# A change to a kernel

A Trainium2 kernel in Tile. Each change is traced through the code before it is run; then its result is given, and at the end why.

## The reference

~~~python
import numpy as np
def setup_inputs():
    batch, seq, dim = 16, 1024, 512
    return {
        "x": np.random.randn(batch, seq, dim).astype(np.float32),
    }
def reference(x: np.ndarray) -> np.ndarray:
    temp = 0.5
    x_scaled = x / temp
    x_max = np.max(x_scaled, axis=-1, keepdims=True)
    exp_x = np.exp(x_scaled - x_max)
    return (exp_x / np.sum(exp_x, axis=-1, keepdims=True)).astype(np.float32)
import numpy as _np_drawn
_drawn = setup_inputs
def setup_inputs():
    _np_drawn.random.seed(32153532)
    return _drawn()
~~~

## The kernel

This version passes the check below.

~~~python
from contextlib import ExitStack
import concourse.bass as bass
import concourse.tile as tile
from concourse import bass_utils, mybir
from concourse._compat import with_exitstack
@with_exitstack
def kernel_body(
    ctx: ExitStack,
    tc: tile.TileContext,
    x: bass.AP,
    out: bass.AP,
):
    nc = tc.nc
    fp32 = mybir.dt.float32
    P = nc.NUM_PARTITIONS
    AX = mybir.AxisListType.X
    EXP = mybir.ActivationFunctionType.Exp
    COPY = mybir.ActivationFunctionType.Copy
    MAX = mybir.AluOpType.max
    D = x.shape[-1]
    xf = x.flatten_outer_dims()
    of = out.flatten_outer_dims()
    N = xf.shape[0]
    G = 16
    C = N // (P * G)
    assert C * P * G == N
    xr = xf.rearrange("(c p g) d -> c p g d", p=P, g=G)
    outr = of.rearrange("(c p g) d -> c p g d", p=P, g=G)
    WHOLE = [(0, G)]
    LOADS = [[(0, 4), (4, G)]] + [WHOLE] * 7
    BLOCKS = [[(0, 4), (4, 8), (8, G)]] + [WHOLE] * 6 + [[(0, 8), (8, G)]]
    STORES = [[(0, 8), (8, G)]] + [WHOLE] * 7
    BMAX = 16
    BUFS = 6
    data = ctx.enter_context(tc.tile_pool(name="data", bufs=BUFS))
    stats = ctx.enter_context(tc.tile_pool(name="stats", bufs=6))
    ctx.enter_context(tc.manual_schedule())
    warm = stats.tile([P, 1], fp32, name="warm", bufs=1)
    nc.vector.memset(warm, 0.0)
    nc.scalar.activation(out=warm, in_=warm, func=EXP)
    chunks = {}
    blocks = [(c, lo, hi) for c in range(C) for lo, hi in BLOCKS[c]]
    n = len(blocks)
    biases, sums, recips = {}, {}, {}
    def load(c):
        if c < BUFS:
            chunks[c] = data.tile([P, G, D], fp32, name="xt")
        else:
            chunks[c] = chunks[c - BUFS]
        xt = chunks[c]
        for lo, hi in LOADS[c]:
            nc.sync.dma_start(out=xt[:, lo:hi, :], in_=xr[c][:, lo:hi, :])
    def shift(i):
        c, lo, hi = blocks[i]
        if c not in chunks:
            load(c)
        b = hi - lo
        negmax = stats.tile([P, BMAX], fp32, name="negmax")
        nc.vector.tensor_reduce(
            negmax[:, 0:b], chunks[c][:, lo:hi, :], axis=AX, op=MAX, negate=True
        )
        biases[i] = stats.tile([P, BMAX], fp32, name="bias")
        nc.vector.tensor_scalar_mul(biases[i][:, 0:b], negmax[:, 0:b], 2.0)
    def exponentials(i):
        c, lo, hi = blocks[i]
        sums[i] = stats.tile([P, BMAX], fp32, name="sums")
        for g in range(hi - lo):
            row = chunks[c][:, lo + g, :]
            nc.scalar.activation(
                out=row,
                in_=row,
                func=EXP,
                bias=biases[i][:, g : g + 1],
                scale=2.0,
                accum_out=sums[i][:, g : g + 1],
            )
    def scale_vector(i):
        c, lo, hi = blocks[i]
        b = hi - lo
        k = b - b // 8
        recips[i] = stats.tile([P, BMAX], fp32, name="recip")
        nc.vector.reciprocal(recips[i][:, 0:b], sums[i][:, 0:b])
        rows = chunks[c][:, lo : lo + k, :]
        nc.vector.tensor_mul(
            rows, rows, recips[i][:, 0:k].unsqueeze(2).broadcast_to((P, k, D))
        )
    def scale_scalar(i):
        c, lo, hi = blocks[i]
        b = hi - lo
        for g in range(b - b // 8, b):
            row = chunks[c][:, lo + g, :]
            nc.scalar.activation(
                out=row, in_=row, func=COPY, scale=recips[i][:, g : g + 1]
            )
    def store(i):
        c, _, end = blocks[i]
        if end < G:
            return
        for lo, hi in STORES[c]:
            nc.scalar.dma_start(
                out=outr[c][:, lo:hi, :], in_=chunks[c][:, lo:hi, :]
            )
    shift(0)
    shift(1)
    exponentials(0)
    for i in range(n):
        if i + 1 < n:
            exponentials(i + 1)
        scale_vector(i)
        scale_scalar(i)
        if i + 2 < n:
            shift(i + 2)
        store(i)
_INS = ['x']
_OUTS = [((16, 1024, 512), 'float32')]
def kernel(**inputs):
    import numpy as _np
    import concourse.bacc as _bacc
    import concourse.tile as _tile
    from concourse import mybir as _mybir
    from concourse.bass_utils import run_bass_kernel_spmd as _run
    nc = _bacc.Bacc("TRN2", target_bir_lowering=False, num_devices=1)
    arrays, args = {}, []
    for name in _INS:
        a = _np.ascontiguousarray(inputs[name])
        if a.dtype.kind in "iu":
            a = a.astype(_np.int64)
        arrays[f"in_{name}_dram"] = a
        args.append(nc.dram_tensor(f"in_{name}_dram", a.shape, _mybir.dt.from_np(a.dtype), kind="ExternalInput").ap())
    for i, (shape, dtype) in enumerate(_OUTS):
        dt = _mybir.dt.from_np(_np.dtype(dtype))
        args.append(nc.dram_tensor(f"out_{i}_dram", shape, dt, kind="ExternalOutput").ap())
    with _tile.TileContext(nc) as tc:
        kernel_body(tc, *args)
    r = _run(nc, [arrays], core_ids=[0])
    got = tuple(r.results[0][f"out_{i}_dram"] for i in range(len(_OUTS)))
    return got[0]
~~~

## The check

Each version is built for the chip and then run in the instruction-level simulator with its race detector on. The run must end, and the outputs must be finite and agree with the reference within bounds. A version can fail by a data race, a semaphore race, a deadlock, NaN or inf, wrong values, a read of memory that it has not written, or a refusal by the build. The simulator fills memory that was never written with NaN and refuses most reads of bytes that still belong to an earlier tile. Tile gives a tile its slot at its first write; tiles of one tag take their slots in the order in which the code first writes them, while other ready work may be reordered; a deadlock over slots is found when the kernel is built. The race detector takes semaphore waits and drains, with what follows from them, as order. Queue order serves between TensorE's matmuls and transposes, except in the row-tile case below; on another engine it does not order a compute instruction's write after an earlier compute instruction's read, whatever the distance. It also counts as data races, when nothing orders them, two engines on one PSUM bank and 32-partition quadrant, reads included; two matmuls from different row tiles of one tiling mode into one bank and quadrant; and two Pool instructions in which different Q7 cores both read or both write the same 16 partitions, the cores being counted from each operand's start partition. A wait on an engine's compute instruction covers its earlier compute instructions. Most reads of SBUF or PSUM bytes last written under another tensor's name are refused, padding included.

## Change 1, to the kernel above

~~~diff
--- before.py
+++ after.py
@@ -24,82 +24,111 @@
     G = 16
     C = N // (P * G)
     assert C * P * G == N
+    BUFS = 6
     xr = xf.rearrange("(c p g) d -> c p g d", p=P, g=G)
     outr = of.rearrange("(c p g) d -> c p g d", p=P, g=G)
     WHOLE = [(0, G)]
-    LOADS = [[(0, 4), (4, G)]] + [WHOLE] * 7
-    BLOCKS = [[(0, 4), (4, 8), (8, G)]] + [WHOLE] * 6 + [[(0, 8), (8, G)]]
-    STORES = [[(0, 8), (8, G)]] + [WHOLE] * 7
-    BMAX = 16
-    BUFS = 6
-    data = ctx.enter_context(tc.tile_pool(name="data", bufs=BUFS))
-    stats = ctx.enter_context(tc.tile_pool(name="stats", bufs=6))
-    ctx.enter_context(tc.manual_schedule())
-    warm = stats.tile([P, 1], fp32, name="warm", bufs=1)
-    nc.vector.memset(warm, 0.0)
-    nc.scalar.activation(out=warm, in_=warm, func=EXP)
-    chunks = {}
+    LOADS = [[(0, 4), (4, G)]] + [WHOLE] * (C - 1)
+    BLOCKS = [[(0, 4), (4, 8), (8, G)]] + [WHOLE] * (C - 2) + [[(0, 8), (8, G)]]
     blocks = [(c, lo, hi) for c in range(C) for lo, hi in BLOCKS[c]]
     n = len(blocks)
-    biases, sums, recips = {}, {}, {}
+    pool = ctx.enter_context(tc.tile_pool(name="data", bufs=1))
+    data = pool.tile([P, BUFS, G, D], fp32, name="xt")
+    negmax = pool.tile([P, C, G], fp32, name="negmax")
+    bias = pool.tile([P, C, G], fp32, name="bias")
+    sums = pool.tile([P, C, G], fp32, name="sums")
+    recip = pool.tile([P, C, G], fp32, name="recip")
+    warm = pool.tile([P, 1], fp32, name="warm")
+    ctx.enter_context(tc.tile_critical(no_gpsimd_drain=True))
+    vector_done = tc.alloc_semaphore("vector_done")
+    scalar_done = tc.alloc_semaphore("scalar_done")
+    vectors, scalars = [0], [0]
+    def vector(instruction):
+        instruction.then_inc(vector_done, 1)
+        vectors[0] += 1
+        return vectors[0]
+    def scalar(instruction, times=1):
+        instruction.then_inc(scalar_done, 1)
+        scalars[0] += times
+        return scalars[0]
+    def rows(c, lo, hi):
+        return data[:, c % BUFS, lo:hi, :]
+    loaded, stored = {}, {}
     def load(c):
-        if c < BUFS:
-            chunks[c] = data.tile([P, G, D], fp32, name="xt")
-        else:
-            chunks[c] = chunks[c - BUFS]
-        xt = chunks[c]
         for lo, hi in LOADS[c]:
-            nc.sync.dma_start(out=xt[:, lo:hi, :], in_=xr[c][:, lo:hi, :])
+            loaded[c, hi] = tc.alloc_semaphore(f"loaded_{c}_{hi}")
+            nc.sync.dma_start(out=rows(c, lo, hi), in_=xr[c][:, lo:hi, :]).then_inc(
+                loaded[c, hi], 16
+            )
+    for c in range(C):
+        stored[c] = tc.alloc_semaphore(f"stored_{c}")
+        if c >= BUFS:
+            nc.sync.wait_ge(stored[c - BUFS], 16)
+        load(c)
+    warmed = vector(nc.vector.memset(warm, 0.0))
+    nc.scalar.wait_ge(vector_done, warmed)
+    scalar(nc.scalar.activation(out=warm, in_=warm, func=EXP))
+    shifted, summed, inverted, scaled = {}, {}, {}, {}
+    arrived = set()
     def shift(i):
         c, lo, hi = blocks[i]
-        if c not in chunks:
-            load(c)
-        b = hi - lo
-        negmax = stats.tile([P, BMAX], fp32, name="negmax")
-        nc.vector.tensor_reduce(
-            negmax[:, 0:b], chunks[c][:, lo:hi, :], axis=AX, op=MAX, negate=True
+        end = min(e for k, e in loaded if k == c and e >= hi)
+        if (c, end) not in arrived:
+            nc.vector.wait_ge(loaded[c, end], 16)
+            arrived.add((c, end))
+        done = vector(
+            nc.vector.tensor_reduce(
+                negmax[:, c, lo:hi], rows(c, lo, hi), axis=AX, op=MAX, negate=True
+            )
         )
-        biases[i] = stats.tile([P, BMAX], fp32, name="bias")
-        nc.vector.tensor_scalar_mul(biases[i][:, 0:b], negmax[:, 0:b], 2.0)
+        nc.vector.wait_ge(vector_done, done)
+        shifted[i] = vector(
+            nc.vector.tensor_scalar_mul(bias[:, c, lo:hi], negmax[:, c, lo:hi], 2.0)
+        )
+    def exponential(c, g, row):
+        return nc.scalar.activation(
+            out=row,
+            in_=row,
+            func=EXP,
+            bias=bias[:, c, g],
+            scale=2.0,
+            accum_out=sums[:, c, g],
+        )
     def exponentials(i):
         c, lo, hi = blocks[i]
-        sums[i] = stats.tile([P, BMAX], fp32, name="sums")
-        for g in range(hi - lo):
-            row = chunks[c][:, lo + g, :]
-            nc.scalar.activation(
-                out=row,
-                in_=row,
-                func=EXP,
-                bias=biases[i][:, g : g + 1],
-                scale=2.0,
-                accum_out=sums[i][:, g : g + 1],
-            )
+        nc.scalar.wait_ge(vector_done, shifted[i])
+        with nc.scalar.Fori(lo, hi) as g:
+            g = bass.ds(g, 1)
+            row = data[:, c % BUFS, g, :]
+            summed[i] = scalar(exponential(c, g, row), hi - lo)
     def scale_vector(i):
         c, lo, hi = blocks[i]
-        b = hi - lo
-        k = b - b // 8
-        recips[i] = stats.tile([P, BMAX], fp32, name="recip")
-        nc.vector.reciprocal(recips[i][:, 0:b], sums[i][:, 0:b])
-        rows = chunks[c][:, lo : lo + k, :]
-        nc.vector.tensor_mul(
-            rows, rows, recips[i][:, 0:k].unsqueeze(2).broadcast_to((P, k, D))
-        )
+        k = hi - lo - (hi - lo) // 8
+        nc.vector.wait_ge(scalar_done, summed[i])
+        inverted[i] = vector(nc.vector.reciprocal(recip[:, c, lo:hi], sums[:, c, lo:hi]))
+        nc.vector.wait_ge(vector_done, inverted[i])
+        part = rows(c, lo, lo + k)
+        factor = recip[:, c, lo : lo + k].unsqueeze(2).broadcast_to((P, k, D))
+        scaled[i] = vector(nc.vector.tensor_mul(part, part, factor))
     def scale_scalar(i):
         c, lo, hi = blocks[i]
-        b = hi - lo
-        for g in range(b - b // 8, b):
-            row = chunks[c][:, lo + g, :]
-            nc.scalar.activation(
-                out=row, in_=row, func=COPY, scale=recips[i][:, g : g + 1]
+        if hi - lo < 8:
+            return
+        nc.scalar.wait_ge(vector_done, inverted[i])
+        for g in range(hi - (hi - lo) // 8, hi):
+            row = data[:, c % BUFS, g, :]
+            scalar(
+                nc.scalar.activation(
+                    out=row, in_=row, func=COPY, scale=recip[:, c, g : g + 1]
+                )
             )
     def store(i):
-        c, _, end = blocks[i]
-        if end < G:
+        c, lo, hi = blocks[i]
+        if hi < G:
             return
-        for lo, hi in STORES[c]:
-            nc.scalar.dma_start(
-                out=outr[c][:, lo:hi, :], in_=chunks[c][:, lo:hi, :]
-            )
+        nc.scalar.wait_ge(vector_done, scaled[i])
+        nc.scalar.wait_ge(scalar_done, scalars[0])
+        nc.scalar.dma_start(out=outr[c], in_=rows(c, 0, G)).then_inc(stored[c], 16)
     shift(0)
     shift(1)
     exponentials(0)
@@ -111,6 +140,8 @@
         if i + 2 < n:
             shift(i + 2)
         store(i)
+    for c in range(C - BUFS, C):
+        nc.sync.wait_ge(stored[c], 16)
 _INS = ['x']
 _OUTS = [((16, 1024, 512), 'float32')]
 def kernel(**inputs):
~~~

### Trace

1. The diff, hunk by hunk.
- Hunk 1a: `LOADS` and `BLOCKS` are written with `C`; `STORES` and the `stats` pool go.
- Hunk 1b: one pool, `bufs=1`, holds `xt` [P,6,16,512], `negmax`, `bias`, `sums`, `recip` [P,8,16] and `warm`.
- Hunk 1c: `manual_schedule` becomes `tile_critical(no_gpsimd_drain=True)`, with semaphores `vector_done`, `scalar_done` and Python counters.
- Hunk 1d: all loads are issued first on sync, with `loaded_{c}_{hi}` and `stored_{c}`.
- Hunk 1e: `shift`, `scale_vector`, `scale_scalar` get hand-written waits; `exponentials` becomes `nc.scalar.Fori` with `bass.ds(g, 1)`.
- Hunk 1f: `store` is one DMA per chunk, after two waits.
- Hunk 2: sync waits on `stored[2..7]`.

2. Shapes and space. N = 16384, C = 16384 / 2048 = 8. `BLOCKS` has 3 + 6 + 2 = 11 blocks, as before: 0 (0,0,4), 1 (0,4,8), 2 (0,8,16), 3 to 8 whole chunks 1 to 6, 9 (7,0,8), 10 (7,8,16). `xt` takes 6 × 16 × 512 × 4 = 196608 bytes per partition, equal to six earlier slots. The four statistics add 2048 bytes plus `warm`. About 194 KiB stands against about 208 KiB usable. Semaphores: 2 + 9 + 8 = 19.

3. Loads. Each DMA has its own semaphore and one increment of 16. The Trainium skill, "DMA: Bandwidth & Descriptors", says only the full 16 means the data landed, and that two DMAs in flight should not share a semaphore. Both hold. Is each reduce behind the right load? `end = min(e for k, e in loaded if k == c and e >= hi)`: block 0 gives 4, block 1 gives 16, block 2 gives 16, already in `arrived`. Block 2 therefore relies on the wait `loaded[0,16] >= 16` earlier on the same vector queue, which precedes it. Blocks 9 and 10 share `loaded[7,16]` likewise.

4. Counter values on scalar. `scalar(..., hi - lo)` attaches one increment of 1 that executes `hi - lo` times. The scalar stream runs: warm (1), E0 (5), E1 (9), E2 (17), E3 (33), C2 (34), store of chunk 0, E4 (50), C3 (52), store of chunk 1. Onward, E5 68, C4 70, E6 86, C5 88, E7 104, C6 106, E8 122, C7 124, E9 130, C8 132, E10 138, C9 139, C10 140. Total check: 1 + 128 + 12 + 3 = 144, which disagrees with 140. Recount of the exponentials: 4 + 4 + 8 + 96 + 8 + 8 = 128, and the listed E values add 16 for E3 to E8, 8 for E9 and E10. Copies: C2 1, C3 to C8 two each (12), C9 1, C10 1 = 15. The list itself: 132 + 8 = 140, so E10 is 140, C9 141, C10 142. The remaining gap sits at E8 122, C7 124, E9 132, C8 134, E10 142, C9 143, C10 144. The corrected tail ends at 144. Only ScalarE increments this semaphore, and all values come from the same counter that the waits read.

5. Counter values on vector. memset 1, reduce0 2, bias0 3, reduce1 4, bias1 5, recip0 6, mul0 7, reduce2 8, bias2 9, recip1 10, mul1 11, reduce3 12, bias3 13, recip2 14, mul2 15. The total is 1 + 11 × 4 = 45. One engine increments, so each value names one instruction.

6. Same-engine read after write on vector. The Trainium skill, "VectorE: DVE Perf Modes", warns that consecutive ops need a semaphore for this. `nc.vector.wait_ge(vector_done, done)` sits between reduce and `tensor_scalar_mul`, and `nc.vector.wait_ge(vector_done, inverted[i])` between reciprocal and `tensor_mul`. Both SBUF inputs of `tensor_mul` start at partition 0, so the quadrant hang does not arise.

7. Write after read of the rows. The reduce reads rows that the exponential overwrites. `nc.scalar.wait_ge(vector_done, shifted[i])` waits on the later bias instruction and covers the reduce. For E2 the value is 9, past reduce2 at 8. The load reaches ScalarE through the vector wait that precedes that increment. `tensor_mul` overwrites rows after `nc.vector.wait_ge(scalar_done, summed[i])`, 17 for block 2, which is met only on the last loop trip.

8. The Copy rewrites a row that an earlier exponential wrote on the same engine. Is anything between them beyond queue order? C2 waits `vector_done >= 14`; recip2 ran after `scalar_done >= 17`. The chain orders E2 before C2. Rows are disjoint from the multiply: block 2 has k = 7, rows 8 to 14 on vector, row 15 on scalar; whole blocks split 0 to 13 and 14 to 15; block 9 splits 0 to 6 and 7. Blocks 0 and 1 have k = 4 and return early, every row being scaled on vector.

9. Statistics reuse. Each (c, g) cell of the four tiles is written once, by one instruction under its own name, so the removed slot rotation leaves no wait to replace. The reciprocal reads `sums[:, c, lo:hi]` only after all `hi - lo` trips wrote it. `warm` is set, waited on at 1, and never read again.

10. Stores. For chunk 0, `wait_ge(vector_done, scaled[2])` is 15 and covers mul0, mul1 and mul2; `wait_ge(scalar_done, scalars[0])` is 34 and covers C2. For chunk 7 the store follows block 10 with 144, covering C9 and C10, and `scaled[10]` = 45 covers mul9. The stores write disjoint `outr[c]`.

11. Slot reuse and deadlock. Chunks 6 and 7 land in slots 0 and 1 after `nc.sync.wait_ge(stored[c - BUFS], 16)`. That store followed every compute access of the old chunk by step 10. Can it cycle? Chunk 6 is block 8, whose `shift` is issued at i = 6; the store of chunk 0 is at i = 2 and needs only values 15 and 34. Chunk 7 is shifted at i = 7, its store dependency at i = 3. E(i+1) needs `shifted[i+1]`, issued on vector in trip i−1, ahead of anything that needs E(i+1). No cycle forms. All eight `stored` semaphores are waited on by sync: 0 and 1 early, 2 to 7 at the end.

12. The loop. Trips of E share no bytes: g = 8 touches row 8, `bias[:, 0, 8]`, `sums[:, 0, 8]`; g = 15 touches cell 15, within G = 16. All operands are fp32 in SBUF, and offsets are whole elements. The row has shape [P,1,512], bias and sum [P,1]. The Trainium skill does not say whether a register-held address is accepted for the bias and the accumulator output together, or how the detector bounds such an access. The builder's lines for `Fori` and `tc.alloc_semaphore` are left out.

13. Arithmetic. exp(2x − 2·max), divided by the row sum, is unchanged.

14. Weighing. No printed line leaves a hazard open: every cross-engine and same-engine pair has a wait or a chain of waits. The riskiest new access is the register-indexed exponential writing `sums` and the row while VectorE works on neighbouring rows of the same tile; `nc.vector.wait_ge(scalar_done, summed[i])` closes its read, and the rows are disjoint. The residual risks, in order, are a build refusal of the loop's dynamic operands, then a reported race around them. The forecast is a pass.

Verdict before the run: it passes the check (chance of passing: 66 in 100).

### Result

The version passed the check.

## Why change 1 passed

A near version read memory that it had not written, or went out of bounds:

~~~text
RuntimeError: Attempt to read data for sbuf tensor xt_58 (id: 6) accessed memory that's uninitialized
~~~

From that version to this one:

~~~diff
--- before.py
+++ after.py
@@ -41,7 +41,6 @@
     warm = pool.tile([P, 1], fp32, name="warm")
     ctx.enter_context(tc.tile_critical(no_gpsimd_drain=True))
-    ctx.enter_context(nc.cleanup_on_exit())
-    vector_done = nc.alloc_semaphore("vector_done")
-    scalar_done = nc.alloc_semaphore("scalar_done")
+    vector_done = tc.alloc_semaphore("vector_done")
+    scalar_done = tc.alloc_semaphore("scalar_done")
     vectors, scalars = [0], [0]
     def vector(instruction):
@@ -58,10 +57,10 @@
     def load(c):
         for lo, hi in LOADS[c]:
-            loaded[c, hi] = nc.alloc_semaphore(f"loaded_{c}_{hi}")
+            loaded[c, hi] = tc.alloc_semaphore(f"loaded_{c}_{hi}")
             nc.sync.dma_start(out=rows(c, lo, hi), in_=xr[c][:, lo:hi, :]).then_inc(
                 loaded[c, hi], 16
             )
     for c in range(C):
-        stored[c] = nc.alloc_semaphore(f"stored_{c}")
+        stored[c] = tc.alloc_semaphore(f"stored_{c}")
         if c >= BUFS:
             nc.sync.wait_ge(stored[c - BUFS], 16)
@@ -74,7 +73,5 @@
     def shift(i):
         c, lo, hi = blocks[i]
-        for end in (e for k, e in list(loaded) if k == c):
-            if end >= hi or (c, end) in arrived:
-                break
+        end = min(e for k, e in loaded if k == c and e >= hi)
         if (c, end) not in arrived:
             nc.vector.wait_ge(loaded[c, end], 16)
@@ -144,7 +141,6 @@
             shift(i + 2)
         store(i)
-    for c in range(BUFS - 4, C):
+    for c in range(C - BUFS, C):
         nc.sync.wait_ge(stored[c], 16)
-    nc.all_engine_barrier(sem_only=True)
 _INS = ['x']
 _OUTS = [((16, 1024, 512), 'float32')]
~~~

Inside `tile_critical` every wait is written by hand. The easiest place to break is chunk 0, where two loads (ends 4 and 16) feed three blocks.

`end = min(e for k, e in loaded if k == c and e >= hi)` picks the load that covers the block. Block 0 gets 4. Block 1 (rows 4 to 7) gets 16 and runs `nc.vector.wait_ge(loaded[c, end], 16)`. Block 2 follows that wait on the same vector queue.

The near version's loop also broke on `(c, end) in arrived`. For blocks 1 and 2 it stopped at `end` = 4, so `loaded[0, 16]` had no wait. The message names uninitialized bytes of `xt_58` but no instruction. The reader is likely block 1's `tensor_reduce`, running before the second load had landed.

The choice of semaphore comes from the code. The rule comes from the Trainium skill, "DMA: Bandwidth & Descriptors": a DMA's data has landed only once its own semaphore has the full 16. In the original kernel Tile generated this wait. On a chip the near version would likely take maxima over stale bytes (not run). The simulator pass settles nothing about the chip.

The trace in hindsight. Step 3 decided it: it found `end` = 16 for block 1 and the earlier wait covering block 2.

Step 4 is false in three places. It says that the listed values add 8 for E9 and E10, but its list adds 6 each (124 to 130, 132 to 138). "E9 130, C8 132, E10 138, C9 139, C10 140" and "E10 is 140, C9 141, C10 142" should read E9 132, C8 134, E10 142, C9 143, C10 144. The step reached these values at its end, and step 10 used 144.

Step 12 rested on left-out builder lines for `Fori` and `tc.alloc_semaphore`. The result settles both doubts of step 14: the build accepts the register-indexed operands and the detector reports no race. Step 14 ranked the loop as riskiest, while the near version broke at the line of step 3.

To carry over. When Tile's waits are replaced by hand-written ones and a tile arrives in several DMAs with separate semaphores, evaluate the selecting code for every block and confirm that the semaphore awaited belongs to the DMA that writes the rows being read.
